# A change to a kernel

A Trainium2 kernel in raw Bass for eight cores. Each change is traced through the code before it is run; then its result is given, and at the end why.

## The inputs

From the reference program:

~~~python
D_MODEL = 1024
BATCH = 8
SEQ = 2048
DEPTH = 2
P_DIM = 256
N_GROUPS = 4
GROUP_WIDTH = D_MODEL // N_GROUPS
HEAD_DIM = 64
N_HEADS = GROUP_WIDTH // HEAD_DIM
DIFF_QK_DIM = HEAD_DIM // 2
MOBA_BLOCK = 256
MOBA_TOPK = 3
Q_BLOCK = 128
GMLP_CHUNK = 128
CONV_WIDTH = 31
FFN_CONV_WIDTH = 3
D_FF = 256 * ((8 * D_MODEL // 3 + 255) // 256)
ROPE_THETA = 10000.0
EPS = 1e-6
def setup_inputs(seed: int = 0) -> dict:
    key = jax.random.key(seed)
    ks = iter(list(jax.random.split(key, 48)))
    L, D, GW = DEPTH, D_MODEL, GROUP_WIDTH
    def nrm(shape, scale):
        return scale * jax.random.normal(next(ks), shape, jnp.float32)
    def gain(shape):
        return 1.0 + nrm(shape, 0.02)
    offsets = jax.random.randint(next(ks), (BATCH, 1), 0, 1024, dtype=jnp.int32)
    positions = offsets + jnp.arange(SEQ, dtype=jnp.int32)[None, :]
    gmlp_bs = 1.0 + nrm((L, N_HEADS, GMLP_CHUNK), 0.01)
    return {
        "x": nrm((BATCH, SEQ, D), 1.0),
        "p": nrm((L, BATCH, SEQ, P_DIM), 1.0),
        "positions": positions,
        "pre_mix_norm": gain((L, D)),
        "w_in": nrm((L, D, 10 * GW), D ** -0.5),
        "gmlp_ln_g": gain((L, GW)),
        "gmlp_ln_b": nrm((L, GW), 0.02),
        "gmlp_ws": nrm((L, N_HEADS, GMLP_CHUNK, GMLP_CHUNK), GMLP_CHUNK ** -0.5),
        "gmlp_bs": gmlp_bs,
        "conv_dw_w": nrm((L, CONV_WIDTH, GW), CONV_WIDTH ** -0.5),
        "conv_dw_b": nrm((L, GW), 0.02),
        "conv_ln_g": gain((L, GW)),
        "conv_ln_b": nrm((L, GW), 0.02),
        "conv_pw_w": nrm((L, GW, GW), GW ** -0.5),
        "conv_pw_b": nrm((L, GW), 0.02),
        "diff_lq1": nrm((L, DIFF_QK_DIM), 0.1),
        "diff_lk1": nrm((L, DIFF_QK_DIM), 0.1),
        "diff_lq2": nrm((L, DIFF_QK_DIM), 0.1),
        "diff_lk2": nrm((L, DIFF_QK_DIM), 0.1),
        "diff_subln_g": gain((L, HEAD_DIM)),
        "out_norm_a": gain((L, GW)),
        "out_norm_b": gain((L, GW)),
        "out_norm_c": gain((L, GW)),
        "w_out": nrm((L, N_GROUPS * GW, D), (N_GROUPS * GW) ** -0.5),
        "post_mix_norm": gain((L, D)),
        "pre_ffn_norm": gain((L, D)),
        "w_up": nrm((L, D, 2 * D_FF), D ** -0.5),
        "ffn_conv_w": nrm((L, FFN_CONV_WIDTH, 2 * D_FF), FFN_CONV_WIDTH ** -0.5),
        "ffn_conv_b": nrm((L, 2 * D_FF), 0.02),
        "w_down": nrm((L, D_FF, D), D_FF ** -0.5),
        "post_ffn_norm": gain((L, D)),
        "pe_gate_norm": gain((L, D)),
        "w_pe_gate": nrm((L, D, D), D ** -0.5),
        "w_pe_proj": nrm((L, P_DIM, D), P_DIM ** -0.5),
    }
~~~

## The kernel

This version passes the check below. Parts that the changes do not touch are left out, as marked.

~~~python
import math
import numpy as np
from contextlib import ExitStack
import concourse.bass as bass
import concourse.mybir as mybir
from concourse.bass_utils import run_bass_kernel_spmd
F32 = mybir.dt.float32
BF16 = mybir.dt.bfloat16
I32 = mybir.dt.int32
AF = mybir.ActivationFunctionType
ALU = mybir.AluOpType
AX = mybir.AxisListType
L = 2
D = 1024
SEQ = 2048
GW = 256
DFF = 2816
NJ = DFF // 128
NT = 4
TW = 512
MASK = 30000.0
BIGG = 1.0e6
EPS = 1e-6
class Sig:
    def __init__(self, sem, known):
        self.sem = sem
        self.n = 0
        self.known = known
        self.seen = {}
    def tick(self, *key):
        self.n += 1
        self.seen[key] = self.n
        return self.sem, 1
    def tick16(self, *key):
        self.n += 16
        self.seen[key] = self.n
        return self.sem, 16
    def at(self, *key):
        if self.known is None:
            return self.sem, 1
        return self.sem, self.known[key]
class Banks:
    def __init__(self, banks):
        self.banks = banks
        self.i = 0
        self.home = {}
        self.freed = [None] * len(banks)
    def take(self, key, freed_by):
        b = self.i % len(self.banks)
        self.i += 1
        self.home[key] = self.banks[b]
        before, self.freed[b] = self.freed[b], freed_by
        return self.banks[b], before
    def of(self, *key):
        return self.home[key]
# ... lines 56 to 61 left out
    def rotT(block):
        h = block // 2
        m = np.zeros((128, 128), np.float32)
        for b0 in range(0, 128, block):
            for i in range(h):
                m[b0 + i + h, b0 + i] = -1.0
                m[b0 + i, b0 + i + h] = 1.0
        return m
# ... lines 70 to 82 left out
    cf = np.concatenate([tril, pmask, invf64[:, None], invf32[:, None], gmask], axis=1).astype(np.float32)
    ind = (-MASK) * (np.arange(SEQ)[None, :] // 256 == np.arange(8)[:, None]).astype(np.float32)
    return np.ascontiguousarray(cmat), np.ascontiguousarray(cf), np.ascontiguousarray(ind)
def _fm(v, c):
    return np.ascontiguousarray(np.asarray(v, np.float32).reshape(c, 128).T)
def _host_params(inp):
# ... lines 89 to 100 left out
    for l in range(L):
        for cc in range(2):
            for hh in range(2):
                gb[l, cc, hh * 64:(hh + 1) * 64, :] = np.tile(bs[l, 2 * cc + hh], 4)[None, :]
    wsT = np.ascontiguousarray(np.asarray(inp["gmlp_ws"], np.float32).transpose(0, 1, 3, 2))
    return np.ascontiguousarray(pv.astype(np.float32)), np.ascontiguousarray(glnb), gb, wsT
PV_OFF = {}
def _pv_layout():
    o = 0
    for name, n in (("vd", L * 5 * 8), ("vg", L * 7 * 2), ("wdw", L * 2 * 31), ("fcw", L * 44 * 3), ("fcb", L * 44), ("gsub", L), ("lamv", L * 4 * 32)):
        PV_OFF[name] = o
        o += n
    return o
PV_N = _pv_layout()
def build(known=None):
    nc = bass.Bass("TRN2", target_bir_lowering=False)
    def din(name, shape, dt=F32):
        return nc.dram_tensor(name, list(shape), dt, kind="ExternalInput").ap()
# ... lines 119 to 135 left out
    out_d = nc.dram_tensor("outT", [D, SEQ], F32, kind="ExternalOutput").ap()
    wup_s = nc.dram_tensor("wup_s", [L, NJ, 128, 8 * 2 * 128], BF16, kind="Internal").ap()
    wdn_s = nc.dram_tensor("wdn_s", [L, 8, 128, NJ * 128], BF16, kind="Internal").ap()
    es = ExitStack()
    sigs = {}
    with es:
        def sig(name):
            s = Sig(es.enter_context(nc.semaphore(name)), None if known is None else known[name])
            sigs[name] = s
            return s
        def tile_(stack, name, cols, dt=F32):
            return stack.enter_context(nc.sbuf_tensor(name, [128, cols], dt))[:, :]
        xT = tile_(es, "xT_sb", 8 * SEQ).rearrange("p (c s) -> p c s", c=8)
        hT = tile_(es, "hT_sb", 8 * SEQ, BF16).rearrange("p (c s) -> p c s", c=8)
        cmat = tile_(es, "cmat_sb", 768, BF16)
        IDENT, ONES, BLK2, R64, R32, TRI = [cmat[:, i * 128:(i + 1) * 128] for i in range(6)]
        cf = tile_(es, "cf_sb", 262)
        TRIL = cf[:, 0:128]
        PMASK = cf[:, 128:256].rearrange("p (q n) -> p q n", n=8)
        INVF = [cf[:, 256:257], cf[:, 257:258]]
        GMASK = cf[:, 258:262]
        pv = tile_(es, "pv_sb", PV_N)
        def PVv(name, n):
            return pv[:, PV_OFF[name]:PV_OFF[name] + n]
        vd = PVv("vd", L * 5 * 8).rearrange("p (l v c) -> p l v c", l=L, v=5)
        vg = PVv("vg", L * 7 * 2).rearrange("p (l v c) -> p l v c", l=L, v=7)
        wdw = PVv("wdw", L * 2 * 31).rearrange("p (l c k) -> p l c k", l=L, c=2)
        fcw = PVv("fcw", L * 44 * 3).rearrange("p (l j k) -> p l j k", l=L, j=44)
        fcb = PVv("fcb", L * 44).rearrange("p (l j) -> p l j", l=L)
        gsub = PVv("gsub", L)
        lamv = PVv("lamv", L * 4 * 32).rearrange("p (l v k) -> p l v k", l=L, v=4)
        lnv = tile_(es, "lnv", 512)
        rstd = tile_(es, "rstd", 512)
# ... lines 169 to 175 left out
        ph = ExitStack()
# ... lines 177 to 181 left out
        ph = ExitStack()
# ... lines 183 to 185 left out
        PA = [tile_(ph, "PA%d" % i, 512, BF16) for i in range(4)]
# ... lines 187 to 194 left out
        kmb = tile_(ph, "kmb", 16, BF16)
        ph.close()
        ph = ExitStack()
        Kd = tile_(ph, "Kd", SEQ, BF16)
        vaugD = tile_(ph, "vaugD", 16 * 2 * 128, BF16).rearrange("p (s h d) -> p s h d", s=16, h=2)
        Qd = [tile_(ph, "Qd%d" % i, 512, BF16) for i in range(NT)]
        PD = [tile_(ph, "PD%d" % i, 512, BF16) for i in range(4)]
        zbD = [tile_(ph, "zbD%d" % i, 512, BF16) for i in range(2)]
        t1D = tile_(ph, "t1D", 512)
        t2D = tile_(ph, "t2D", 512)
        rdenD = tile_(ph, "rdenD", 512)
        ods = [tile_(ph, "ods%d" % i, 512) for i in range(2)]
        Qm = [[tile_(ph, "Qm%d_%d" % (i, g), 512, BF16) for g in range(4)] for i in range(2)]
        ph.close()
        ph = ExitStack()
        uT = tile_(ph, "uT", 2 * SEQ, BF16).rearrange("p (c s) -> p c s", c=2)
        vgl = tile_(ph, "vgl", 16 * 256, BF16).rearrange("p (n d) -> p n d", n=16)
        glnb = tile_(ph, "glnb_sb", 512).rearrange("p (v d) -> p v d", v=2)
        gb = tile_(ph, "gb_sb", 1024).rearrange("p (c s) -> p c s", c=2)
        wsf = tile_(ph, "wsf", 512).rearrange("p (h i) -> p h i", h=4)
        wsb = tile_(ph, "wsb", 512, BF16).rearrange("p (h i) -> p h i", h=4)
        stats = tile_(ph, "stats", 16 * 6)
        mv = tile_(ph, "mv", 32).rearrange("p (n k) -> p n k", k=2)
        rsd = tile_(ph, "rsd", 16)
        vtmp = tile_(ph, "vtmp", 256)
# ... lines 220 to 222 left out
        ph = ExitStack()
# ... lines 224 to 233 left out
        ph = ExitStack()
# ... lines 235 to 237 left out
        ph = ExitStack()
# ... lines 239 to 247 left out
        ph = ExitStack()
# ... lines 249 to 254 left out
        psb = [es.enter_context(nc.psum_tensor("ps%d" % i, [128, 512], F32))[:, :] for i in range(8)]
        A = Banks(psb[0:4])
        B = Banks(psb[4:8])
# ... lines 258 to 260 left out
        ld_up = [sig("ld_up%d" % i) for i in range(3)]
        ld_dn = [sig("ld_dn%d" % i) for i in range(3)]
        ld_pe = sig("ld_pe")
        ld_wg = [sig("ld_wg%d" % i) for i in range(4)]
        precast = sig("precast")
        st_out = sig("st_out")
        nstat, proj, rot, vps, gps, tps, score, pvm = [sig(n) for n in ("pe_nstat", "pe_proj", "pe_rot", "pe_vps", "pe_gate", "pe_tps", "pe_score", "pe_pv")]
        dconv, mmix, outp, upp, dnp, pgate, pemb, pwm = [sig(n) for n in ("pe_dconv", "pe_mmix", "pe_out", "pe_up", "pe_down", "pe_pgate", "pe_pemb", "pe_pw")]
        nsq, nln, nrs, zcp, vcp, qbc, ex, fin = [sig(n) for n in ("act_nsq", "act_nln", "act_nrs", "act_zcp", "act_vcp", "act_qbias", "act_exp", "act_fin")]
        tabs, lame, gel, ln2, sgm, cyc, sil_, pwc = [sig(n) for n in ("act_sin", "act_lam", "act_gelu", "act_ln2", "act_sig", "act_conv", "act_silu", "act_pw")]
        ycp_a, ucp, utap, hsave, ggl, psg = [sig(n) for n in ("act_ycp", "act_ucp", "act_utap", "act_halo", "act_ffgelu", "act_psig")]
        nout, rtab, qk1, qk2, qkr, kmean, gate, bst = [sig(n) for n in ("dve_nout", "dve_rtab", "dve_qk1", "dve_qk2", "dve_qkr", "dve_kmean", "dve_gate", "dve_bst")]
        msets, ofin, lamd, odd, qms, wsm, bnst, vlt, vlo, smx = [sig(n) for n in ("dve_set", "dve_ofin", "dve_lam", "dve_od", "dve_qm", "dve_ws", "dve_bn", "dve_vlt", "dve_vln", "dve_smix")]
        dia, glu, cst, ynm, ycp_v, xad, hcp, tp1, tp0, fmul, pmul, padd = [sig(n) for n in ("dve_diag", "dve_glu", "dve_cstat", "dve_yn", "dve_ycp", "dve_xadd", "dve_hcp", "dve_tap1", "dve_tap0", "dve_fmul", "dve_pmul", "dve_padd")]
        def sl(t):
            return slice(t * TW, (t + 1) * TW)
        SQ, SQ_BEFORE, RS_BEFORE = {}, {}, {}
        squares, scaled = [], []
        def plan_norm(key, C, last_use):
            for c in range(C):
                SQ[key, c] = sq[len(squares) % 3]
                if len(squares) >= 3:
                    SQ_BEFORE[key, c] = squares[-3]
                squares.append((key, c))
            if scaled:
                RS_BEFORE[key] = scaled[-1]
            scaled.append((key, last_use))
# ... lines 288 to 309 left out
        def done_norm0(l):
            return nout.at(("x", l, 0, 3), 7)
        def done_moba(l):
            return nout.at(("a", l, 3), 1)
        def done_diff(l):
            return nout.at(("d", l, 1, 3), 0)
        def done_gmlp(l):
            return nout.at(("b", l, 3), 1)
        def done_conv(l):
            return nout.at(("c", l, 3), 1)
        def done_out(l):
            return xad.at("o", l, 3, 7)
        def done_ffn(l):
            return xad.at("f", l, 3, 7)
        def done_gate(l):
            return padd.at(l, 7, 3)
        WORDER = (0, 1, 2, 7, 8, 9, 3, 4, 5, 6)
        NB_IN = len(WORDER)
        NB_ALL = NB_IN + 4 * NT
        DSCALE = 32.0 ** -0.5
        def wblock(i):
            return ws[i % 4]
        def loaded(l, i):
            return ld_ws[i % 4].at(l, i)
        def pe_norm(e, key, C, lhs):
            bank, before = B.take(key, (nrs, key))
            if before is not None:
                e.wait_ge(*before[0].at(*before[1:]))
            for c in range(C):
                e.wait_ge(*nsq.at(key, c))
                e.matmul(bank, lhsT=lhs, rhs=SQ[key, c], start=c == 0, stop=c == C - 1).then_inc(*nstat.tick(key, c))
        def pe_take(e, banks, key, freed_by):
            bank, before = banks.take(key, freed_by)
            if before is not None:
                e.wait_ge(*before[0].at(*before[1:]))
            return bank
        def pe_proj(e, key, w, cs, t, freed_by):
            bank = pe_take(e, A, key, freed_by)
            for kc in range(7):
                e.matmul(bank, lhsT=w[:, kc, cs], rhs=hT[:, kc, sl(t)], start=kc == 0, stop=False)
            e.matmul(bank, lhsT=w[:, 7, cs], rhs=hT[:, 7, sl(t)], start=False, stop=True).then_inc(*proj.tick(*key))
        def pe_rope(e, key, RM, zb):
            bank = pe_take(e, A, ("rot",) + key, (qk2,) + key)
            e.wait_ge(*zcp.at(*key))
            e.matmul(bank, lhsT=RM, rhs=zb, start=True, stop=True).then_inc(*rot.tick(*key))
        def pe_vproj(e, grp, l, c, w):
            cs = slice(c * 128, (c + 1) * 128)
            for g in range(4):
                bank = pe_take(e, A, ("v", grp, l, c, g), (vcp, grp, l, c, g))
                for s4 in range(4):
                    s = g * 4 + s4
                    for kc in range(8):
                        i = e.matmul(bank[:, s4 * 128:(s4 + 1) * 128], lhsT=hT[:, kc, s * 128:(s + 1) * 128], rhs=w[:, kc, cs], start=kc == 0, stop=kc == 7)
                i.then_inc(*vps.tick(grp, l, c, g))
        def zb_slot(zbs, c, kind, t):
            return zbs[(c * 8 + (4 if kind == "q" else 0) + t) % 2]
        def pe_moba(e, l):
            e.wait_ge(*tabs.at(l, 0, "C"))
            wq, wk, wv = wblock(0), wblock(1), wblock(2)
            for c in range(2):
# ... lines 370 to 378 left out
                for qt in range(NT):
# ... lines 380 to 382 left out
                    for hh in range(2):
                        bank = pe_take(e, A, ("g", l, c, qt, hh), (gate, l, c, qt, hh))
                        e.wait_ge(*qkr.at(*key, hh))
                        for j in range(4):
                            i = e.matmul(bank[:, j * 8:(j + 1) * 8], lhsT=Qa[qt][hh][0:64, j * 128:(j + 1) * 128], rhs=kmb[0:64, hh * 8:(hh + 1) * 8], start=True, stop=True)
# ... lines 388 to 393 left out
                for qt in range(NT):
                    for hh in range(2):
                        O = pe_take(e, B, ("O", "a", l, c, qt, hh), (ofin, "a", l, c, qt, hh))
# ... lines 397 to 399 left out
                        for kt in range(nk + 2):
                            if kt < nk:
# ... lines 402 to 405 left out
                                if jd >= 0:
                                    i = e.matmul(bank[:, c0:c0 + 128], lhsT=IDENT, rhs=TRI, start=False, stop=True)
                                i.then_inc(*score.tick("a", l, c, qt, hh, kt))
                            if kt >= 2:
                                k2 = kt - 2
                                c0 = max(0, 128 * (k2 - 4 * qt))
                                e.wait_ge(*ex.at("a", l, c, qt, hh, k2))
                                e.matmul(O[:, c0:512], lhsT=vaugA[:, k2, hh, :], rhs=PA[p_slot("a", c, qt, hh, k2)][:, c0:512], start=k2 == 0, stop=k2 == nk - 1).then_inc(*pvm.tick("a", l, c, qt, hh, k2))
            for t in range(NT):
                pe_norm(e, ("a", l, t), 2, ONES)
        P_AT, P_BEFORE = {}, {}
# ... lines 417 to 428 left out
        def p_slot(grp, *name):
            return P_AT[(grp,) + name]
        def pe_diff(e, l):
            e.wait_ge(*tabs.at(l, 1, "C"))
            wq, wk, wv = wblock(3), wblock(4), wblock(5)
            for c in range(2):
# ... lines 435 to 439 left out
                    pe_rope(e, key, R32, zb_slot(zbD, c, "k", t))
                e.wait_ge(*loaded(l, 5))
                pe_vproj(e, "d", l, c, wv)
                e.wait_ge(*loaded(l, 3))
                for qt in range(NT):
                    key = ("d", l, c, "q", qt)
                    pe_proj(e, key, wq, cs, qt, (zcp,) + key)
                    pe_rope(e, key, R32, zb_slot(zbD, c, "q", qt))
                for qt in range(NT):
                    for hh in range(2):
                        O = [pe_take(e, B, ("O", "d", l, c, qt, hh, m), (ofin, "d", l, c, qt, hh, m)) for m in range(2)]
                        nk = 4 * qt + 4
                        e.wait_ge(*qms.at(l, c, qt, 3))
                        for kt in range(nk + 1):
                            for m in range(2):
                                if kt < nk:
                                    jd = kt - 4 * qt
                                    c0 = max(0, 128 * jd)
                                    bank = pe_take(e, A, ("s", "d", l, c, qt, hh, kt, m), (ex, "d", l, c, qt, hh, kt, m))
                                    i = e.matmul(bank[:, c0:512], lhsT=Kd[:, kt * 128:(kt + 1) * 128], rhs=Qm[qt % 2][hh * 2 + m][:, c0:512], start=True, stop=jd < 0)
                                    if jd >= 0:
                                        i = e.matmul(bank[:, c0:c0 + 128], lhsT=IDENT, rhs=TRI, start=False, stop=True)
                                    i.then_inc(*score.tick("d", l, c, qt, hh, kt, m))
                            for m in range(2):
                                if kt >= 1:
                                    k2 = kt - 1
                                    c0 = max(0, 128 * (k2 - 4 * qt))
                                    e.wait_ge(*ex.at("d", l, c, qt, hh, k2, m))
                                    e.matmul(O[m][:, c0:512], lhsT=vaugD[:, k2, hh, :], rhs=PD[p_slot("d", c, qt, hh, k2, m)][:, c0:512], start=k2 == 0, stop=k2 == nk - 1).then_inc(*pvm.tick("d", l, c, qt, hh, k2, m))
                        if hh == 0 and qt > 0:
                            pe_norm(e, ("d", l, c, qt - 1), 1, BLK2)
                pe_norm(e, ("d", l, c, NT - 1), 1, BLK2)
        def pe_gmlp(e, l):
# ... lines 473 to 486 left out
            for t in range(NT):
                pss = [pe_take(e, A, ("mm", l, t, cc), (smx, l, t, cc, 0)) for cc in range(2)]
                for s4 in range(4):
                    n = t * 4 + s4
                    e.wait_ge(*vlo.at(l, n))
                    for cc in range(2):
                        for hh in range(2):
# ... lines 494 to 533 left out
        def ycp(dc):
            return ycp_a if dc % 2 == 0 else ycp_v
# ... lines 536 to 604 left out
        def act_norm(e, key, C, src, ready, n_feat, eps=EPS):
            for c in range(C):
                if ready is not None:
                    e.wait_ge(*ready(c))
                if (key, c) in SQ_BEFORE:
                    e.wait_ge(*nstat.at(*SQ_BEFORE[key, c]))
                e.activation(out=SQ[key, c], in_=src(c), func=AF.Square).then_inc(*nsq.tick(key, c))
            act_rstd(e, key, nstat.at(key, C - 1), B.of(*key), 1.0 / n_feat, eps)
        def act_rstd(e, key, ready, src, scale, eps):
            e.wait_ge(*ready)
            if key in RS_BEFORE:
                e.wait_ge(*nrs.at(RS_BEFORE[key][0]))
            e.activation(out=lnv, in_=src, func=AF.Ln, scale=scale, bias=eps).then_inc(*nln.tick(key))
            e.wait_ge(*nln.at(key))
            if key in RS_BEFORE:
                use = RS_BEFORE[key][1]
                e.wait_ge(*use[0].at(*use[1:]))
            e.activation(out=rstd, in_=lnv, func=AF.Exp, scale=-0.5).then_inc(*nrs.tick(key))
        def act_zcopy(e, key, zb, before):
            e.wait_ge(*proj.at(*key))
            if before is not None:
                e.wait_ge(*rot.at(*before))
                e.wait_ge(*qk1.at(*before))
            e.activation(out=zb, in_=A.of(*key), func=AF.Copy).then_inc(*zcp.tick(*key))
        def zb_before(grp, l, c, kind, t):
            n = c * 8 + (4 if kind == "q" else 0) + t - 2
            if n < 0:
                return None
            return (grp, l, n // 8, "q" if n % 8 >= 4 else "k", n % 4)
        def act_vcopy(e, grp, l, c, vaug):
            for g in range(4):
                e.wait_ge(*vps.at(grp, l, c, g))
                if c > 0:
                    e.wait_ge(*pvm.at(*last_pv(grp, l, c - 1)))
                else:
                    e.wait_ge(*msets.at(grp, l))
                e.activation(out=vaug[:, g * 4:(g + 1) * 4, :, 0:64], in_=A.of("v", grp, l, c, g).rearrange("p (s h d) -> p s h d", s=4, h=2), func=AF.Copy).then_inc(*vcp.tick(grp, l, c, g))
        def last_pv(grp, l, c):
            return (grp, l, c, NT - 1, 1, 4 * NT - 1) + ((1,) if grp == "d" else ())
        def act_recip(e, O, ready, rden, before, name):
            e.wait_ge(*ready)
            if before is not None:
                e.wait_ge(*before)
            e.activation(out=rden[0:64, :], in_=O[64:128, :], func=AF.Ln).then_inc(*fin.tick(*name, "ln"))
            e.wait_ge(*fin.at(*name, "ln"))
            e.activation(out=rden[0:64, :], in_=rden[0:64, :], func=AF.Exp, scale=-1.0).then_inc(*fin.tick(*name, "exp"))
        def act_tables(e, l, which):
            for tab, dst in (("S", ropeS), ("C", ropeC)):
                e.wait_ge(*rtab.at(l, which, tab))
                e.activation(out=dst, in_=ropev, func=AF.Sin, scale=2 * math.pi * (1 - 1e-6)).then_inc(*tabs.tick(l, which, tab))
# ... lines 655 to 756 left out
        def act_ycopies(e, grp, l, t, yt, ready, bank):
            for dc in range(0, 8, 2):
                e.wait_ge(*ready(dc))
                if t > 0:
                    e.wait_ge(*xad.at(grp, l, t - 1, dc))
                e.activation(out=yt[:, dc, :], in_=bank(dc), func=AF.Copy).then_inc(*ycp_a.tick(grp, l, t, dc))
        def act_out(e, l):
            e.wait_ge(*done_conv(l))
            for t in range(NT):
                act_ycopies(e, "o", l, t, yt_o, lambda dc: outp.at(l, t, dc), lambda dc: B_or_A("o", l, t, dc))
                act_norm(e, ("o", l, t), 8, lambda c: yt_o[:, c, :], lambda c: ycp(c).at("o", l, t, c), D)
        def B_or_A(*key):
            return A.of(*key) if key in A.home else B.of(*key)
# ... lines 770 to 795 left out
        def act_gelu(e, l, t, j):
            e.wait_ge(*tp0.at(l, t, j, 0))
            e.activation(out=cvo[j % 2][0], in_=cvo[j % 2][0], func=AF.Gelu_apprx_tanh).then_inc(*ggl.tick(l, t, j))
        def act_gate(e, l):
            e.wait_ge(*done_ffn(l))
            for t in range(NT):
                act_norm(e, ("x", l, 4, t), 8, lambda c: xT[:, c, sl(t)], None, D)
            for dc in range(8):
                for t in range(NT):
                    n = dc * NT + t
                    e.wait_ge(*pgate.at(l, dc, t))
                    if n >= 2:
                        e.wait_ge(*pmul.at(l, *divmod(n - 2, NT)))
                    e.activation(out=sgt[n % 2], in_=A.of("pg", l, dc, t), func=AF.Sigmoid).then_inc(*psg.tick(l, dc, t))
# ... lines 810 to 826 left out
        def dve_norm(e, key, C, src, dst, gain):
            e.wait_ge(*nrs.at(key))
            for c in range(C):
                e.scalar_tensor_tensor(out=dst(c), in0=src(c), scalar=gain(c), in1=rstd, op0=ALU.mult, op1=ALU.mult).then_inc(*nout.tick(key, c))
        def dve_tables(e, l, which):
            e.wait_ge(*ld_pos.at(l, which))
            for tab, shift in (("S", 0.0), ("C", 0.25)):
                if tab == "C":
                    e.wait_ge(*tabs.at(l, which, "S"))
                e.tensor_scalar(out=ropev, in0=posi, scalar1=INVF[which], scalar2=shift, op0=ALU.mult, op1=ALU.add).then_inc(*rtab.tick(l, which, tab, 0))
                e.wait_ge(*rtab.at(l, which, tab, 0))
                e.tensor_copy(out=ropek, in_=ropev).then_inc(*rtab.tick(l, which, tab, 1))
                e.wait_ge(*rtab.at(l, which, tab, 1))
                e.tensor_tensor(out=ropev, in0=ropev, in1=ropek, op=ALU.subtract).then_inc(*rtab.tick(l, which, tab))
        def dve_rope12(e, key, zb, t, t1, t2):
            e.wait_ge(*zcp.at(*key))
            if (("r",) + key) in ROPE_BEFORE:
                e.wait_ge(*qkr.at(*ROPE_BEFORE[("r",) + key]))
            e.tensor_tensor(out=t1, in0=zb, in1=ropeC[:, sl(t)], op=ALU.mult).then_inc(*qk1.tick(*key))
            e.wait_ge(*rot.at(*key))
            e.tensor_tensor(out=t2, in0=A.of("rot", *key), in1=ropeS[:, sl(t)], op=ALU.mult).then_inc(*qk2.tick(*key))
            e.wait_ge(*qk2.at(*key))
        ROPE_BEFORE = {}
# ... lines 850 to 854 left out
        def dve_moba(e, l):
            e.wait_ge(*tabs.at(l, 0, "C"))
            e.memset(vaugA[:, :, :, 64:128], 1.0).then_inc(*msets.tick("a", l))
            e.memset(bstg4, 0.0).then_inc(*msets.tick("b", l))
            for c in range(2):
                for t in range(NT):
                    key = ("a", l, c, "k", t)
                    dve_rope12(e, key, zb_slot(zbA, c, "k", t), t, t1A, t2A)
                    for hh in range(2):
                        if c > 0 and t == 0:
                            e.wait_ge(*score.at("a", l, 0, NT - 1, hh, 4 * NT - 1))
                        e.tensor_tensor(out=Kaug[hh][0:64, sl(t)], in0=t1A[hh * 64:(hh + 1) * 64, :], in1=t2A[hh * 64:(hh + 1) * 64, :], op=ALU.add).then_inc(*qkr.tick(*key, hh))
                for hh in range(2):
                    e.wait_ge(*qkr.at("a", l, c, "k", NT - 1, hh))
                    if c > 0:
                        e.wait_ge(*gps.at(l, c - 1, NT - 1, hh))
                    e.tensor_reduce(out=kmf[0:64, hh * 8:(hh + 1) * 8], in_=Kaug[hh][0:64, :].rearrange("p (n k) -> p n k", k=256), axis=AX.X, op=ALU.add).then_inc(*kmean.tick(l, c, hh, 0))
                    e.wait_ge(*kmean.at(l, c, hh, 0))
                    e.tensor_scalar(out=kmb[0:64, hh * 8:(hh + 1) * 8], in0=kmf[0:64, hh * 8:(hh + 1) * 8], scalar1=1.0 / 256, scalar2=None, op0=ALU.mult).then_inc(*kmean.tick(l, c, hh, 1))
                for qt in range(NT):
                    key = ("a", l, c, "q", qt)
                    dve_rope12(e, key, zb_slot(zbA, c, "q", qt), qt, t1A, t2A)
                    for hh in range(2):
                        if c > 0:
                            e.wait_ge(*score.at("a", l, c - 1, qt, hh, 4 * qt + 3))
                        e.tensor_tensor(out=Qa[qt][hh][0:64, :], in0=t1A[hh * 64:(hh + 1) * 64, :], in1=t2A[hh * 64:(hh + 1) * 64, :], op=ALU.add).then_inc(*qkr.tick(*key, hh))
                    for hh in range(2):
                        name = (l, c, qt, hh)
# ... lines 883 to 900 left out
                for qt in range(NT):
                    for hh in range(2):
                        name = ("a", l, c, qt, hh)
                        e.wait_ge(*fin.at(*name, "exp"))
                        e.tensor_tensor(out=catT[hh * 64:(hh + 1) * 64, c, sl(qt)], in0=B.of("O", *name)[0:64, :], in1=rdenA[0:64, :], op=ALU.mult).then_inc(*ofin.tick(*name))
            for t in range(NT):
                dve_norm(e, ("a", l, t), 2, lambda c: catT[:, c, sl(t)], lambda c: catT[:, c, sl(t)], lambda c: vg[:, l, 4, c:c + 1])
        def dve_lambda(e, l):
            lam_init = 0.8 - 0.6 * math.exp(-0.3 * l)
            e.tensor_tensor(out=prod[:, 0:32], in0=lamv[:, l, 0, :], in1=lamv[:, l, 1, :], op=ALU.mult).then_inc(*lamd.tick(l, "p0"))
            e.tensor_tensor(out=prod[:, 32:64], in0=lamv[:, l, 2, :], in1=lamv[:, l, 3, :], op=ALU.mult).then_inc(*lamd.tick(l, "p1"))
            e.wait_ge(*lamd.at(l, "p1"))
            e.tensor_reduce(out=lt[:, 0:2], in_=prod.rearrange("p (n k) -> p n k", k=32), axis=AX.X, op=ALU.add).then_inc(*lamd.tick(l, "sum"))
            e.wait_ge(*lame.at(l))
            e.tensor_tensor(out=lt[:, 4:5], in0=lt[:, 3:4], in1=lt[:, 2:3], op=ALU.subtract).then_inc(*lamd.tick(l, "dif"))
            e.wait_ge(*lamd.at(l, "dif"))
            e.tensor_scalar(out=lt[:, 5:6], in0=lt[:, 4:5], scalar1=-lam_init, scalar2=None, op0=ALU.add).then_inc(*lamd.tick(l, "neg"))
            e.tensor_scalar(out=lt[:, 6:7], in0=gsub[:, l:l + 1], scalar1=1.0 - lam_init, scalar2=None, op0=ALU.mult).then_inc(*lamd.tick(l, "gs"))
        def dve_qmask(e, l, c, qt):
            for g in range(4):
                if qt >= 2:
                    e.wait_ge(*score.at("d", l, c, qt - 2, 1, 4 * (qt - 2) + 3, 1))
                elif c > 0:
                    e.wait_ge(*score.at("d", l, c - 1, qt + 2, 1, 4 * (qt + 2) + 3, 1))
                e.tensor_scalar(out=Qm[qt % 2][g], in0=Qd[qt], scalar1=GMASK[:, g:g + 1], scalar2=None, op0=ALU.mult).then_inc(*qms.tick(l, c, qt, g))
        def dve_diff(e, l):
            e.wait_ge(*tabs.at(l, 1, "C"))
            dve_lambda(e, l)
            e.wait_ge(*lamd.at(l, "gs"))
            e.memset(vaugD[:, :, :, 64:128], 1.0).then_inc(*msets.tick("d", l))
            for c in range(2):
                for t in range(NT):
                    key = ("d", l, c, "k", t)
                    dve_rope12(e, key, zb_slot(zbD, c, "k", t), t, t1D, t2D)
                    if c > 0 and t == 0:
                        e.wait_ge(*score.at("d", l, 0, NT - 1, 1, 4 * NT - 1, 1))
                        e.wait_ge(*odd.at(l, 0, NT - 1, 1))
                    e.tensor_tensor(out=Kd[:, sl(t)], in0=t1D, in1=t2D, op=ALU.add).then_inc(*qkr.tick(*key, 0))
                for qt in range(NT):
                    key = ("d", l, c, "q", qt)
                    dve_rope12(e, key, zb_slot(zbD, c, "q", qt), qt, t1D, t2D)
                    if c > 0:
                        e.wait_ge(*qms.at(l, c - 1, qt, 3))
                    e.tensor_tensor(out=Qd[qt], in0=t1D, in1=t2D, op=ALU.add).then_inc(*qkr.tick(*key, 0))
                e.wait_ge(*qkr.at("d", l, c, "q", NT - 1, 0))
                dve_qmask(e, l, c, 0)
                for qt in range(NT):
                    for hh in range(2):
                        hs = slice(hh * 64, (hh + 1) * 64)
                        if (qt, hh) != (0, 0):
                            e.wait_ge(*odd.at(l, c, *((qt, 0) if hh else (qt - 1, 1))))
                        for m, tt in ((0, t1D), (1, t2D)):
                            name = ("d", l, c, qt, hh, m)
                            e.wait_ge(*fin.at(*name, "exp"))
                            e.tensor_tensor(out=tt[0:64, :], in0=B.of("O", *name)[0:64, :], in1=rdenD[0:64, :], op=ALU.mult).then_inc(*ofin.tick(*name))
                        e.wait_ge(*ofin.at("d", l, c, qt, hh, 1))
                        if qt >= 2:
                            e.wait_ge(*nout.at(("d", l, c, qt - 2), 0))
                        elif c > 0:
                            e.wait_ge(*nout.at(("d", l, c - 1, qt + 2), 0))
                        e.scalar_tensor_tensor(out=ods[qt % 2][hs, :], in0=t2D[0:64, :], scalar=lt[0:64, 5:6], in1=t1D[0:64, :], op0=ALU.mult, op1=ALU.add).then_inc(*odd.tick(l, c, qt, hh))
                        if hh == 0 and qt > 0:
                            dve_norm(e, ("d", l, c, qt - 1), 1, lambda _: ods[(qt - 1) % 2], lambda _: catT[:, 6 + c, sl(qt - 1)], lambda _: lt[:, 6:7])
                        if hh == 0 and qt + 1 < NT:
                            dve_qmask(e, l, c, qt + 1)
                dve_norm(e, ("d", l, c, NT - 1), 1, lambda _: ods[(NT - 1) % 2], lambda _: catT[:, 6 + c, sl(NT - 1)], lambda _: lt[:, 6:7])
        def dve_gmlp(e, l):
            e.wait_ge(*done_diff(l))
            e.wait_ge(*ld_g.at(l))
            for h in range(4):
                e.tensor_tensor(out=wsb[:, h, :], in0=wsf[:, h, :], in1=TRIL, op=ALU.mult).then_inc(*wsm.tick(l, h))
            for n in range(16):
                e.wait_ge(*gel.at("v", l, n // 2))
                e.bn_stats(out=stats[:, n * 6:(n + 1) * 6], in_=vgl[:, n, :]).then_inc(*bnst.tick(l, n, "stats"))
                e.wait_ge(*bnst.at(l, n, "stats"))
                e.bn_aggr(out=mv[:, n, :], in_=stats[:, n * 6:(n + 1) * 6]).then_inc(*bnst.tick(l, n, "aggr"))
            e.wait_ge(*ln2.at(l, "exp"))
            for t in range(NT):
                for s4 in range(4):
                    n = t * 4 + s4
                    if n > 0:
                        e.wait_ge(*vlo.at(l, n - 1))
                    e.tensor_scalar(out=vtmp, in0=vgl[:, n, :], scalar1=mv[:, n, 0:1], scalar2=rsd[:, n:n + 1], op0=ALU.subtract, op1=ALU.mult).then_inc(*vlt.tick(l, n, 0))
                    e.wait_ge(*vlt.at(l, n, 0))
                    e.tensor_tensor(out=vtmp, in0=vtmp, in1=glnb[:, 0, :], op=ALU.mult).then_inc(*vlt.tick(l, n, 1))
                    e.wait_ge(*vlt.at(l, n, 1))
                    if n >= 2:
                        e.wait_ge(*mmix.at(l, n - 2))
                    e.tensor_tensor(out=vln[n % 2], in0=vtmp, in1=glnb[:, 1, :], op=ALU.add).then_inc(*vlo.tick(l, n))
                for cc in range(2):
                    e.wait_ge(*mmix.at(l, 4 * t + 3))
                    if t > 0 or cc > 0:
                        e.wait_ge(*smx.at(l, *((t, 0) if cc else (t - 1, 1)), 1))
                    e.tensor_tensor(out=stmp, in0=A.of("mm", l, t, cc), in1=gb[:, cc, :], op=ALU.add).then_inc(*smx.tick(l, t, cc, 0))
                    e.wait_ge(*smx.at(l, t, cc, 0))
                    e.wait_ge(*gel.at("u", l, t, cc))
                    e.tensor_tensor(out=catT[:, 2 + cc, sl(t)], in0=stmp, in1=uT[:, cc, sl(t)], op=ALU.mult).then_inc(*smx.tick(l, t, cc, 1))
            for t in range(NT):
                dve_norm(e, ("b", l, t), 2, lambda c: catT[:, 2 + c, sl(t)], lambda c: catT[:, 2 + c, sl(t)], lambda c: vg[:, l, 5, c:c + 1])
        def dve_conv(e, l):
            e.wait_ge(*done_gmlp(l))
            e.memset(ybuf[:, 0:32], 0.0).then_inc(*dia.tick(l, "pad"))
            for cc in range(2):
                if cc > 0:
                    e.wait_ge(*dconv.at(l, 0, NT - 1))
                for k in range(31):
                    e.tensor_scalar(out=diag[:, k, :], in0=IDENT, scalar1=wdw[:, l, cc, k:k + 1], scalar2=None, op0=ALU.mult).then_inc(*dia.tick(l, cc, k))
                for t in range(NT):
                    e.wait_ge(*sgm.at(l, cc, t))
                    e.wait_ge(*proj.at("ca", l, cc, t))
                    e.tensor_tensor(out=ybuf[:, 32 + t * TW:32 + (t + 1) * TW], in0=A.of("ca", l, cc, t), in1=sg, op=ALU.mult).then_inc(*glu.tick(l, cc, t))
            for t in range(NT):
                key = ("ln", l, t)
                e.wait_ge(*nstat.at(("ln1", l, t), 1))
                if t > 0:
                    e.wait_ge(*ynm.at(l, t - 1, 1))
                e.tensor_scalar(out=mstat, in0=B.of("ln1", l, t), scalar1=1.0 / GW, scalar2=None, op0=ALU.mult).then_inc(*cst.tick(l, t, 0))
                e.wait_ge(*cst.at(l, t, 0))
                if t > 0:
                    e.wait_ge(*nln.at(("ln", l, t - 1)))
                e.tensor_tensor(out=m2, in0=mstat, in1=mstat, op=ALU.mult).then_inc(*cst.tick(l, t, 1))
                e.wait_ge(*cst.at(l, t, 1))
                e.wait_ge(*nstat.at(key, 1))
                e.scalar_tensor_tensor(out=m2, in0=B.of("ln2", l, t), scalar=1.0 / GW, in1=m2, op0=ALU.mult, op1=ALU.subtract).then_inc(*cst.tick(l, t, 2))
                e.wait_ge(*nrs.at(key))
                for cc in range(2):
                    if t > 0 or cc > 0:
                        e.wait_ge(*sil_.at(l, *((t, 0) if cc else (t - 1, 1))))
                    e.tensor_tensor(out=yn, in0=cy[:, cc, sl(t)], in1=mstat, op=ALU.subtract).then_inc(*cst.tick(l, t, 3 + cc))
                    e.wait_ge(*cst.at(l, t, 3 + cc))
                    e.tensor_tensor(out=yn, in0=yn, in1=rstd, op=ALU.mult).then_inc(*ynm.tick(l, t, cc))
            for t in range(NT):
                dve_norm(e, ("c", l, t), 2, lambda c: catT[:, 4 + c, sl(t)], lambda c: catT[:, 4 + c, sl(t)], lambda c: vg[:, l, 6, c:c + 1])
        def dve_post(e, grp, l, t, yt, vi, ready, bank):
            for dc in range(1, 8, 2):
                e.wait_ge(*ready(dc))
                if t > 0:
                    e.wait_ge(*xad.at(grp, l, t - 1, dc))
                e.tensor_copy(out=yt[:, dc, :], in_=bank(dc)).then_inc(*ycp_v.tick(grp, l, t, dc))
            dve_norm(e, (grp, l, t), 8, lambda c: yt[:, c, :], lambda c: yt[:, c, :], lambda c: vd[:, l, vi, c:c + 1])
            for dc in range(8):
                e.wait_ge(*nout.at((grp, l, t), dc))
                e.tensor_tensor(out=xT[:, dc, sl(t)], in0=xT[:, dc, sl(t)], in1=yt[:, dc, :], op=ALU.add).then_inc(*xad.tick(grp, l, t, dc))
        def dve_out(e, l):
            e.wait_ge(*done_conv(l))
            for t in range(NT):
                dve_post(e, "o", l, t, yt_o, 1, lambda dc: outp.at(l, t, dc), lambda dc: A.of("o", l, t, dc))
        def dve_ffn(e, l):
# ... lines 1049 to 1054 left out
            for t in range(NT):
                for j in range(NJ):
                    n = t * NJ + j
                    s = j % 2
                    for gi in range(2):
# ... lines 1060 to 1066 left out
                        e.wait_ge(*utap.at(l, t, j, gi))
                        e.scalar_tensor_tensor(out=tap[s][gi], in0=ub[s][gi][:, 1:513], scalar=fcw[:, l, jj, 1:2], in1=tap[s][gi], op0=ALU.mult, op1=ALU.add).then_inc(*tp1.tick(l, t, j, gi))
                        e.wait_ge(*tp1.at(l, t, j, gi))
                        if n >= 2:
                            e.wait_ge(*fmul.at(l, *divmod(n - 2, NJ)))
                        e.scalar_tensor_tensor(out=cvo[s][gi], in0=ub[s][gi][:, 0:512], scalar=fcw[:, l, jj, 0:1], in1=tap[s][gi], op0=ALU.mult, op1=ALU.add).then_inc(*tp0.tick(l, t, j, gi))
                    if held is not None:
                        dve_fmul(e, l, *held)
# ... lines 1075 to 1078 left out
        def dve_fmul(e, l, t, j):
            e.wait_ge(*ggl.at(l, t, j))
            e.wait_ge(*tp0.at(l, t, j, 1))
            if t > 0:
                e.wait_ge(*dnp.at(l, t - 1, 7))
            e.tensor_tensor(out=fT[:, j, :], in0=cvo[j % 2][0], in1=cvo[j % 2][1], op=ALU.mult).then_inc(*fmul.tick(l, t, j))
        def dve_gate(e, l):
            e.wait_ge(*done_ffn(l))
# ... lines 1087 to 1131 left out
        def pool_block(e, l, i):
            if i >= 4:
                e.wait_ge(*freed_block(l, i - 4))
            if i < NB_IN:
                src = w_in_d[l].rearrange("(k p) n -> p k n", p=128)[:, :, WORDER[i] * 256:(WORDER[i] + 1) * 256]
            else:
                db = (i - NB_IN) % 4
                src = w_out_d[l].rearrange("(k p) n -> p k n", p=128)[:, :, db * 256:(db + 1) * 256]
            e.dma_start(out=wblock(i), in_=src).then_inc(*ld_ws[i % 4].tick16(l, i))
# ... lines 1141 to 1199 left out
        def sp_up(e, l, n):
            if n >= 3:
                e.wait_ge(*upp.at(l, *divmod(n - 3, NJ), 1))
            e.dma_start(out=wups[n % 3].rearrange("p k g n -> p (k g n)"), in_=wup_s[l, n % NJ]).then_inc(*ld_up[n % 3].tick16(l, n))
        def sp_down(e, l, n):
            if n >= 3:
                e.wait_ge(*dnp.at(l, *divmod(n - 3, 8)))
            e.dma_start(out=wdns[n % 3].rearrange("p j n -> p (j n)"), in_=wdn_s[l, n % 8]).then_inc(*ld_dn[n % 3].tick16(l, n))
# ... lines 1208 to 1214 left out
_CACHE = {}
def _prep_inputs(inp):
    cmat, cf, ind = _host_consts()
# ... lines 1218 to 1232 left out
def kernel(**inputs):
    if "nc" not in _CACHE:
        _CACHE["nc"] = build(build()[1])[0]
    nc = _CACHE["nc"]
    maps = _prep_inputs(inputs)
    res = run_bass_kernel_spmd(nc, maps, core_ids=list(range(8)))
    out = np.stack([np.asarray(r["outT"], np.float32).T for r in res.results], axis=0)
    return np.ascontiguousarray(out)
~~~

## The check

Each version is built for the chip and then run in the instruction-level simulator with its race detector on. The run must end, and the outputs must be finite and agree with the reference within bounds. A version can fail by a data race, a semaphore race, a deadlock, NaN or inf, wrong values, a read of memory that it has not written, or a refusal by the build. The simulator fills memory that was never written with NaN and refuses most reads of bytes that still belong to an earlier tile.

## Change 1, to the kernel above

~~~diff
--- before.py
+++ after.py
@@ -153,7 +153,6 @@
         TRIL = cf[:, 0:128]
         PMASK = cf[:, 128:256].rearrange("p (q n) -> p q n", n=8)
         INVF = [cf[:, 256:257], cf[:, 257:258]]
-        GMASK = cf[:, 258:262]
         pv = tile_(es, "pv_sb", PV_N)
         def PVv(name, n):
             return pv[:, PV_OFF[name]:PV_OFF[name] + n]
@@ -204,7 +203,6 @@
         t2D = tile_(ph, "t2D", 512)
         rdenD = tile_(ph, "rdenD", 512)
         ods = [tile_(ph, "ods%d" % i, 512) for i in range(2)]
-        Qm = [[tile_(ph, "Qm%d_%d" % (i, g), 512, BF16) for g in range(4)] for i in range(2)]
         ph.close()
         ph = ExitStack()
         uT = tile_(ph, "uT", 2 * SEQ, BF16).rearrange("p (c s) -> p c s", c=2)
@@ -270,7 +268,7 @@
         tabs, lame, gel, ln2, sgm, cyc, sil_, pwc = [sig(n) for n in ("act_sin", "act_lam", "act_gelu", "act_ln2", "act_sig", "act_conv", "act_silu", "act_pw")]
         ycp_a, ucp, utap, hsave, ggl, psg = [sig(n) for n in ("act_ycp", "act_ucp", "act_utap", "act_halo", "act_ffgelu", "act_psig")]
         nout, rtab, qk1, qk2, qkr, kmean, gate, bst = [sig(n) for n in ("dve_nout", "dve_rtab", "dve_qk1", "dve_qk2", "dve_qkr", "dve_kmean", "dve_gate", "dve_bst")]
-        msets, ofin, lamd, odd, qms, wsm, bnst, vlt, vlo, smx = [sig(n) for n in ("dve_set", "dve_ofin", "dve_lam", "dve_od", "dve_qm", "dve_ws", "dve_bn", "dve_vlt", "dve_vln", "dve_smix")]
+        msets, ofin, lamd, odd, wsm, bnst, vlt, vlo, smx = [sig(n) for n in ("dve_set", "dve_ofin", "dve_lam", "dve_od", "dve_ws", "dve_bn", "dve_vlt", "dve_vln", "dve_smix")]
         dia, glu, cst, ynm, ycp_v, xad, hcp, tp1, tp0, fmul, pmul, padd = [sig(n) for n in ("dve_diag", "dve_glu", "dve_cstat", "dve_yn", "dve_ycp", "dve_xadd", "dve_hcp", "dve_tap1", "dve_tap0", "dve_fmul", "dve_pmul", "dve_padd")]
         def sl(t):
             return slice(t * TW, (t + 1) * TW)
@@ -449,14 +447,15 @@
                     for hh in range(2):
                         O = [pe_take(e, B, ("O", "d", l, c, qt, hh, m), (ofin, "d", l, c, qt, hh, m)) for m in range(2)]
                         nk = 4 * qt + 4
-                        e.wait_ge(*qms.at(l, c, qt, 3))
+                        e.wait_ge(*qkr.at("d", l, c, "q", qt, 0))
                         for kt in range(nk + 1):
                             for m in range(2):
                                 if kt < nk:
                                     jd = kt - 4 * qt
                                     c0 = max(0, 128 * jd)
                                     bank = pe_take(e, A, ("s", "d", l, c, qt, hh, kt, m), (ex, "d", l, c, qt, hh, kt, m))
-                                    i = e.matmul(bank[:, c0:512], lhsT=Kd[:, kt * 128:(kt + 1) * 128], rhs=Qm[qt % 2][hh * 2 + m][:, c0:512], start=True, stop=jd < 0)
+                                    g = slice(hh * 64 + m * 32, hh * 64 + m * 32 + 32)
+                                    i = e.matmul(bank[:, c0:512], lhsT=Kd[g, kt * 128:(kt + 1) * 128], rhs=Qd[qt][g, c0:512], start=True, stop=jd < 0, tile_position=(hh * 64 + m * 32, 0))
                                     if jd >= 0:
                                         i = e.matmul(bank[:, c0:c0 + 128], lhsT=IDENT, rhs=TRI, start=False, stop=True)
                                     i.then_inc(*score.tick("d", l, c, qt, hh, kt, m))
@@ -916,13 +915,6 @@
             e.wait_ge(*lamd.at(l, "dif"))
             e.tensor_scalar(out=lt[:, 5:6], in0=lt[:, 4:5], scalar1=-lam_init, scalar2=None, op0=ALU.add).then_inc(*lamd.tick(l, "neg"))
             e.tensor_scalar(out=lt[:, 6:7], in0=gsub[:, l:l + 1], scalar1=1.0 - lam_init, scalar2=None, op0=ALU.mult).then_inc(*lamd.tick(l, "gs"))
-        def dve_qmask(e, l, c, qt):
-            for g in range(4):
-                if qt >= 2:
-                    e.wait_ge(*score.at("d", l, c, qt - 2, 1, 4 * (qt - 2) + 3, 1))
-                elif c > 0:
-                    e.wait_ge(*score.at("d", l, c - 1, qt + 2, 1, 4 * (qt + 2) + 3, 1))
-                e.tensor_scalar(out=Qm[qt % 2][g], in0=Qd[qt], scalar1=GMASK[:, g:g + 1], scalar2=None, op0=ALU.mult).then_inc(*qms.tick(l, c, qt, g))
         def dve_diff(e, l):
             e.wait_ge(*tabs.at(l, 1, "C"))
             dve_lambda(e, l)
@@ -940,10 +932,8 @@
                     key = ("d", l, c, "q", qt)
                     dve_rope12(e, key, zb_slot(zbD, c, "q", qt), qt, t1D, t2D)
                     if c > 0:
-                        e.wait_ge(*qms.at(l, c - 1, qt, 3))
+                        e.wait_ge(*score.at("d", l, c - 1, qt, 1, 4 * qt + 3, 1))
                     e.tensor_tensor(out=Qd[qt], in0=t1D, in1=t2D, op=ALU.add).then_inc(*qkr.tick(*key, 0))
-                e.wait_ge(*qkr.at("d", l, c, "q", NT - 1, 0))
-                dve_qmask(e, l, c, 0)
                 for qt in range(NT):
                     for hh in range(2):
                         hs = slice(hh * 64, (hh + 1) * 64)
@@ -961,8 +951,6 @@
                         e.scalar_tensor_tensor(out=ods[qt % 2][hs, :], in0=t2D[0:64, :], scalar=lt[0:64, 5:6], in1=t1D[0:64, :], op0=ALU.mult, op1=ALU.add).then_inc(*odd.tick(l, c, qt, hh))
                         if hh == 0 and qt > 0:
                             dve_norm(e, ("d", l, c, qt - 1), 1, lambda _: ods[(qt - 1) % 2], lambda _: catT[:, 6 + c, sl(qt - 1)], lambda _: lt[:, 6:7])
-                        if hh == 0 and qt + 1 < NT:
-                            dve_qmask(e, l, c, qt + 1)
                 dve_norm(e, ("d", l, c, NT - 1), 1, lambda _: ods[(NT - 1) % 2], lambda _: catT[:, 6 + c, sl(NT - 1)], lambda _: lt[:, 6:7])
         def dve_gmlp(e, l):
             e.wait_ge(*done_diff(l))
~~~

### Trace

1. Hunks in order.
 - The view `GMASK = cf[:, 258:262]` goes; `cf` stays at 262 columns.
 - The eight `Qm` tiles go (512 BF16 columns each).
 - Semaphore `dve_qm` / `qms` goes.
 - `pe_diff`: the wait moves from `qms(l,c,qt,3)` to `qkr("d",l,c,"q",qt,0)`. The score matmul reads 32-partition slices of `Kd` and `Qd[qt]`, with `tile_position=(hh*64+m*32, 0)`.
 - `dve_qmask` goes.
 - `dve_diff`, Q part: the wait before overwriting `Qd[qt]` moves from `qms` to `score(...,4*qt+3,1)`. The wait on `qkr("d",l,c,"q",NT-1,0)` and the first `dve_qmask` call go.
 - `dve_diff`, output loop: the second `dve_qmask` call goes.

2. Removed names. `GMASK`, `Qm`, `qms` and `dve_qmask` have no remaining use in the printed lines. Part of `act_diff` is left out. SBUF shrinks by 8 x 1024 bytes per partition in that phase, so space is not at stake.

3. Operands of the new matmul. (hh,m) = (0,0), (0,1), (1,0), (1,1) give partitions 0:32, 32:64, 64:96, 96:128 and tile rows 0, 32, 64, 96. `lhsT=Kd[g, kt*128:(kt+1)*128]` is 32 x 128, `rhs=Qd[qt][g, c0:512]` is 32 x up to 512, both BF16 in SBUF, with equal start partitions. The output is 128 partitions of one fp32 bank, column tile 0. The Trainium skill (TensorE page) says the tile row must match the operands' start partition at 0/32/64/96, which holds.
 Meaning: the old `Qm` at index `hh*2+m` was `Qd` masked by column g of the mask. `_host_consts` is partly left out, but head width 64 and `DIFF_QK_DIM` 32 make group g the 32 rows from 32g. Contracting only those rows gives the same sum. No wrong value appears.

4. Do row tiles meet in one bank? For qt=0, hh=0, kt=0, m=0 takes an A bank and m=1 the next. Scores m=0 and m=1 write different banks. A bank returns four takes later, behind the `ex` (or `qk2`/`zcp`) wait in `pe_take`. For kt=0, `jd`=0, a second matmul with `IDENT` and `TRI` accumulates into the same bank with `start=False`. It uses all 128 rows, including the first matmul's row group, and the skill has matmuls complete in program order. The first matmul covers `c0:512`, so the accumulated columns were written. No conflict is found here.

5. Does the new PE wait cover `Qd[qt]` and `Kd`? `qkr` is incremented by DVE only. In each c, the four K adds tick before the four Q adds, so reaching the value of ("q",0) requires four K ticks as well; DVE is a strict FIFO. For qt=3 the value includes all Q ticks. Both operands are written before the first score read. `vaugD` is still reached through `ex`. The added wait closes.

6. Overwriting `Qd` at c=1. The wait on `score("d",l,0,qt,1,4*qt+3,1)` names the last score of that qt: hh=1, kt=nk-1, m=1. For qt=0 this is kt=3, for qt=3 kt=15. All earlier readers are matmuls that finish no later. PE issues all c=0 scores before c=1, and the DVE steps they need (`ofin` for c=0) come earlier in DVE order. So there is neither a cycle nor an early overwrite.
 `Kd` at c=1 keeps its wait on the last score of c=0.

7. The removed `e.wait_ge(*qkr.at("d", l, c, "q", NT - 1, 0))`. What else did it order? It stood between the last Q add and the output loop. The last Q add is `e.tensor_tensor(out=Qd[qt], in0=t1D, in1=t2D, op=ALU.add)` with qt=3: it reads `t1D` and `t2D` on all 128 partitions. The first DVE writes afterwards are, for qt=0, hh=0, m=0 and 1, `e.tensor_tensor(out=tt[0:64, :], ...)` with tt = `t1D`, then `t2D`. These overwrite bytes that the add reads.
 The guard on those writes is `if (qt, hh) != (0, 0): e.wait_ge(*odd.at(...))`, which is skipped for exactly (0,0). The old wait on `qkr` NT-1 therefore carried this write-after-read order.

8. Is the order still obtained through `fin`? The write waits for `fin("d",l,c,0,0,m,"exp")`. ACT raises it after the O bank is accumulated, which needs `pvm`, hence `ex`, hence `score` for qt=0. Previously PE waited for `qms(l,c,0,3)`, also issued after the `qkr` NT-1 wait. Now PE at qt=0 waits only for `qkr("d",l,c,"q",0,0)`, three Q adds short of the last one.
 The bank reuse path: qt=0, hh=0 takes 8 score banks from A's four, so it meets the bank of the last rotation and waits `qk2("d",l,c,"q",3)`. That is the multiply writing `t2D`, the instruction before the add. It does not show that the add has finished reading. The `zcp` waits come earlier still.
 No `qkr` value above ("q",0) is waited for by PE before these `fin` increments in the printed code. The unseen part of `act_diff` could hold another wait, but its helper `act_recip` shows waits on `ready`, on `before` and on its own `fin` ("ln") only.

9. Does program order on DVE suffice? The two accesses sit on the same engine with no semaphore between the add's completion and the overwrite. The Trainium skill (VectorE page) warns that its per-instruction drain does not make a same-engine read-after-write safe; it does not settle this write-after-read. The kernel itself guards this kind of hazard: `dve_rope12` waits for `qkr` of the preceding use before writing `t1`, `ods` waits for `nout`, `vtmp` waits for `vlo(l,n-1)`, and ACT waits for its own `nrs` before rewriting `lnv`. The last is a pure same-engine write-after-read. So the detector most plausibly counts only semaphore order.

10. First trip with numbers: l=0, c=0. K adds tick 4, Q adds tick 4. PE starts score qt=0 after the fifth of these. The eighth add (qt=3) reads `t1D`; the `t1D[0:64]` overwrite waits `fin` only. Between them DVE waits for nothing above `qk2`. The same pair recurs at c=1 and in layer 1. For (0,1) and later, the `odd` wait follows the first writes and comes too late.

11. Remaining waits removed with `dve_qmask`: its `score` waits protected `Qm` alone, which no longer exists. `ods` reuse keeps its `nout` wait. At c=1, the first `t1D` write follows `dve_norm` of qt=3, whose `nrs` depends through `nsq` on `odd`, so that reuse is ordered.

12. Weighing. The row-tiled scores, the `Qd` reuse and the PE wait all close. The open fault is the `t1D`/`t2D` overwrite at (qt,hh)=(0,0), no longer ordered after the Q add for qt=3. It is met first in layer 0, c=0, on every build, since the missing edge does not depend on timing. Doubt remains whether the detector treats same-engine order as enough, and whether the builder takes row position 96. The forecast is a data race.

Verdict before the run: it fails with a data race (chance of passing: 20 in 100).

### Result

The version failed with a data race.

~~~text
RaceCondition: Single-core race (core 0)
WRITE(t1D) without proper synchronization with prior op READ(t1D) which is DVE instruction #285, but this WRITE is only synchronized with DVE instructions through #284.
Prior Instruction I-24501 : DVE TensorTensor out=[dt.bfloat16@Qd3_set:[[512, 128], [1, 512]]] in=[dt.float32@t1D_set:[[512, 128], [1, 512]], dt.float32@t2D_set:[[512, 128], [1, 512]]] op=AluOpType.add  update:S[dve_qkr]++1
Current Instruction I-24503 : DVE TensorTensor out=[dt.float32@t1D_set:[[512, 64], [1, 512]]] in=[dt.float32@ps4_set:[[512, 64], [1, 512]], dt.float32@rdenD_set:[[512, 64], [1, 512]]] op=AluOpType.mult  update:S[dve_ofin]++1
~~~

## Trying a fix

Steps 7 and 10 found it: instruction #285 is the `Qd3` add reading `t1D`, and the `t1D[0:64]` multiply is ordered only through #284. The removed wait on `qkr` at `NT - 1` is the fault; restored before the loop, it covers `t1D` and `t2D` in both trips.

~~~diff
--- before.py
+++ after.py
@@ -935,4 +935,5 @@
                         e.wait_ge(*score.at("d", l, c - 1, qt, 1, 4 * qt + 3, 1))
                     e.tensor_tensor(out=Qd[qt], in0=t1D, in1=t2D, op=ALU.add).then_inc(*qkr.tick(*key, 0))
+                e.wait_ge(*qkr.at("d", l, c, "q", NT - 1, 0))
                 for qt in range(NT):
                     for hh in range(2):
~~~

The DVE wait counts the last Q add of each c, so both first overwrites come after its reads of `t1D` and `t2D`. The awaited increment is earlier in DVE order, so no cycle and no new tick arise. The remaining risk is a second fault hidden behind the stop: the row tiles at 64 and 96, the full-row mask matmul accumulating into a row tile's bank, or the reuse of `Qd` at c=1. Those paths close on reading, so a pass is likely. Chance of passing: 88 in 100.

The patched version passed the check.

The pass confirms the cause: the restored wait closes the missing edge, and no second fault was hidden behind it in the simulator; the patched version was not run on a chip. The patch cures the fault. It gives up no part of the change: `Qm` and `dve_qmask` stay gone, and DVE would next wait on `fin` in any case. Directly before the first `tt[0:64, :]` multiply would serve equally.

## Why change 1 failed

The rule comes from the message: on DVE, issue order alone does not order an overwrite after an earlier instruction's read. Before the change, the wait placed for `dve_qmask` also covered the scratch tiles. The run does not show whether a chip would be harmed: the VectorE page measures stale reads for read-after-write, and its drain note says the next op waits for an empty pipe, except that an op that is not held starts earlier.

The trace in hindsight. Steps 7 and 8 decided it. Steps 2 and 8 speak of a part of `act_diff` being left out or unseen; none of it is printed, only helpers such as `act_recip`. Step 11's claim about c=1 rests on `act_diff` too. Step 9's reading of the detector was a guess; the message confirms that DVE issue order alone does not order this pair. The patched version settles the doubt of step 12 about row position 96 for build and simulator only.

To carry over. When a removed helper takes a completion wait with it, list every buffer whose reuse that wait ordered, including scratch tiles such as `t1D` whose own guard skips the first trip.
